# A change to a kernel

A Trainium2 kernel in raw Bass. Each change is traced through the code before it is run; then its result is given, and at the end why.

## The inputs

From the reference program:

~~~python
D_MODEL = 1024
BATCH = 1
SEQ = 128
DEPTH = 2
DEC_BATCH = 1
DEC_SEQ = 256
PAST_LEN = 128
GRID_W = 64
MIX_W = D_MODEL
NA_HEADS = 8
NA_HD = MIX_W // 2 // NA_HEADS
NA_W = NA_HEADS * NA_HD
NA_KH = 8
NA_KW = 16
NA_QCB = 16
NA_KCB = 32
CTX_QBLK = 128
GDN_HEADS = 4
GDN_DK = MIX_W // 2 // GDN_HEADS
GDN_DV = GDN_DK
GDN_W = GDN_HEADS * GDN_DV
CONV_K = 5
GDN_CHUNK = 64
ROPE_BASE = 10000.0
N_GROUPS = 4
EXP_PER_GROUP = 4
N_EXPERTS = N_GROUPS * EXP_PER_GROUP
TOP_K = 2
EXPERT_FF = D_MODEL // 2
EPS = 1e-6
N_IN = 3 * NA_W + 4 * GDN_W + 4 * GDN_HEADS
SPLITS = (NA_W, 2 * NA_W, 3 * NA_W, 3 * NA_W + 3 * GDN_W, 3 * NA_W + 4 * GDN_W, 3 * NA_W + 4 * GDN_W + 2 * GDN_HEADS)
kernel_name = "hybrid_na_gdn_hmoe_diffusion_step"
F32 = jnp.float32
~~~

The reference program's inputs, by name, type and shape:

~~~text
x_prompt: float32 [1, 128, 1024]
x_sample: float32 [1, 256, 1024]
c: float32 [1, 1024]
cache_k: float32 [1, 2, 128, 8, 64]
cache_v: float32 [1, 2, 128, 8, 64]
state_ssm: float32 [1, 2, 2, 4, 128, 128]
c_ctx: float32 [1024]
ada_w: float32 [2, 1024, 6144]
ada_b: float32 [2, 6144]
norm1_g: float32 [2, 1024]
norm2_g: float32 [2, 1024]
w_in: float32 [2, 1024, 3600]
w_out: float32 [2, 1024, 1024]
na_qn_g: float32 [2, 64]
na_kn_g: float32 [2, 64]
na_rpb: float32 [2, 8, 15, 31]
gdn_conv_w: float32 [2, 5, 1536]
gdn_a_log: float32 [2, 2, 4]
gdn_dt_bias: float32 [2, 2, 4]
gdn_norm_g: float32 [2, 128]
moe_w_rg: float32 [2, 1024, 4]
moe_b_rg: float32 [2, 4]
moe_w_re: float32 [2, 1024, 16]
moe_b_re: float32 [2, 16]
moe_w1: float32 [2, 16, 1024, 512]
moe_w3: float32 [2, 16, 1024, 512]
moe_w2: float32 [2, 16, 512, 1024]
~~~

## The kernel

This version passes the check below. Parts that the changes do not touch are left out, as marked.

~~~python
from contextlib import ExitStack
import concourse.bass as bass
import numpy as np
from concourse import mybir
ALU = mybir.AluOpType
ACT = mybir.ActivationFunctionType
F32 = mybir.dt.float32
BF16 = mybir.dt.bfloat16
I32 = mybir.dt.int32
U32 = mybir.dt.uint32
AX = mybir.AxisListType.X
P = 128
D = 1024
KC = D // P
CTX, LAT, PAST = 128, 256, 128
TOK = CTX + LAT
TILES = TOK // P
STREAM = [0, 1, 1]
DEPTH = 2
HEADS, HD = 8, 64
GRID_W, ROWS, NA_KW = 64, LAT // 64, 16
RPB_H, RPB_W = 15, 31
GH, GD = 4, 128
CONV = 5
N_IN = 3600
BA = 4 * GH
EXPERTS, GROUPS, PER = 16, 4, 4
FF = 512
EPS = 1e-6
BIG = 1.0e30
SLAB = 4096
N_ADA, N_WIN, N_OUT, N_MOE = 12, 7, 2, 3 * EXPERTS
# ... lines 33 to 39 stand in the diff
N_SMALL = 3 * DEPTH + 7
N_SCRAP = 920
LEVELS = 7
def constants():
    t = np.arange(P)
    parts = {
        "ident": np.eye(P),
        "ones": np.ones((P, P)),
        "le": t[:, None] <= t[None, :],
        "ge": t[:, None] >= t[None, :],
        "gt": t[:, None] > t[None, :],
        "lt": t[:, None] < t[None, :],
    }
    levels = np.zeros((P, 2, LEVELS, P))
    for level in range(LEVELS):
        half = 1 << level
        block, upper = t // (2 * half), (t // half) % 2
        same = block[:, None] == block[None, :]
        levels[:, 0, level] = same & (upper[:, None] == 0) & (upper[None, :] == 1)
        levels[:, 1, level] = same & (upper[:, None] == 1) & (upper[None, :] == 0)
    parts["levels"] = levels
    half = GD // 2
    freq = (10000.0 ** (-np.arange(0, half, 2, dtype=np.float32) / np.float32(half))).astype(np.float32)
    tok = np.arange(LAT)
    cos, sin = np.zeros((P, 2, 2, 32), np.float32), np.zeros((P, 2, 2, 32), np.float32)
    for tile in range(2):
        for axis, pos in enumerate((tok // GRID_W, tok % GRID_W)):
            ang = pos[tile * P:(tile + 1) * P].astype(np.float32)[:, None] * freq
            cos[:, tile, axis], sin[:, tile, axis] = np.cos(ang), np.sin(ang)
    parts["cos"], parts["sin"] = cos, sin
    col = GRID_W - 1 - t % GRID_W
    parts["flip"] = (t[:, None] // GRID_W == t[None] // GRID_W) & (col[:, None] == t[None] % GRID_W)
    start = np.clip(col - NA_KW // 2, 0, GRID_W - NA_KW)
    kcol = np.arange(GRID_W)
    inside = (kcol[None] >= start[:, None]) & (kcol[None] < start[:, None] + NA_KW)
    parts["window"] = np.broadcast_to(np.where(inside, 0.0, -BIG)[:, None], (P, ROWS, GRID_W))
    parts["first"] = np.broadcast_to(4.0 - np.arange(4), (P, 4))
    parts["row0"] = np.broadcast_to(np.arange(EXPERTS) * 1.0, (P, EXPERTS))
    parts["slot"] = np.broadcast_to(t.astype(np.float64), (P, P))
    parts["tokid"] = np.stack([np.stack([t, np.full(P, tile)], 1) for tile in range(TILES)], 1)
    parts["eps"] = np.full((P, 1), EPS)
    at, where, cols = 0, {}, []
    for name, a in parts.items():
        a = np.asarray(a, np.float32)
        where[name] = (at, a.shape[1:])
        cols.append(a.reshape(P, -1))
        at += cols[-1].shape[1]
    return where, np.ascontiguousarray(np.concatenate(cols, 1))
def pre_slabs():
    out = []
    for l in range(DEPTH):
        ada = [("ada", l, i) for i in range(EARLY, N_ADA)]
        if l + 1 < DEPTH:
            ada += [("ada", l + 1, i) for i in range(EARLY)]
        first = [("ada", 0, i) for i in range(EARLY)] if l == 0 else []
        out.append(first + [("win", l, j) for j in range(N_WIN)] + ada + [("wout", l, j) for j in range(N_OUT)])
    return out
# ... lines 97 to 106 stand in the diff
            made += 1
            if now[-1][1] == KC - 1:
                break
        products.append(now)
        for s, k in now:
            if k == KC - 1:
                rows_at[point + 1].append(s)
                cols_at[point + 2].append(s)
    assert not todo
    return list(zip(products, rows_at, cols_at))
class Counts:
    def __init__(self):
        self.seen = {}
    def __call__(self, sem, more=1):
        self.seen[sem.name] = self.seen.get(sem.name, 0) + more
        return self.seen[sem.name]
def over(ap, n):
    return ap.unsqueeze(2).broadcast_to([ap.shape[0], ap.shape[1], n])
def heads(ap, n):
    return ap.unsqueeze(1).broadcast_to([ap.shape[0], n, ap.shape[1]])
def flat(a):
    return a.rearrange("p h n -> p (h n)")
def program(nc, x_prompt, x_sample, c, cache_k, cache_v, state_ssm, c_ctx, ada_w, ada_b, norm1_g,
            norm2_g, w_in, w_out, na_qn_g, na_kn_g, na_rpb, gdn_conv_w, gdn_a_log, gdn_dt_bias,
            gdn_norm_g, moe_w_rg, moe_b_rg, moe_w_re, moe_b_re, moe_w1, moe_w3, moe_w2, tables,
            y_prompt, y_sample, new_k, new_v, new_state, where, debug=None, CAP=P):
    OVER = (TOK + CAP - 1) // CAP - 1
    ctx = ExitStack()
    with ctx:
        def sb(name, shape, dt=F32):
            return ctx.enter_context(nc.sbuf_tensor(name, shape, dt))
        def sem(name):
            return ctx.enter_context(nc.semaphore(name))
        bank = [ctx.enter_context(nc.psum_tensor(f"bank{i}", [P, 512], F32)) for i in range(8)]
        tok_dram = nc.dram_tensor("tok_dram", [TOK, D], F32, kind="Internal").ap()
        expert_dram = nc.dram_tensor("expert_dram", [(1 + OVER) * EXPERTS * CAP, D], F32, kind="Internal").ap()
        const = sb("const", list(tables.shape))
        ring = sb("ring", [P, PRE_SLOTS, SLAB])
        x = sb("x", [P, TILES, D])
        hT = sb("hT", [P, KC, TOK])
        cols = sb("cols", [P, 3, P])
# ... lines 148 to 209 left out
        state = [take(512).rearrange("p (h n) -> p h n", h=GH) for _ in range(2)]
# ... lines 211 to 254 left out
        for_dve, dve_emptied = sem("for_dve"), sem("dve_emptied")
# ... lines 256 to 290 left out
        state_in = sem("state_in")
        state_out = sem("state_out")
# ... lines 293 to 330 left out
        job = {}
        block = ctx.enter_context(nc.Block())
        @block.tensor
        def _(pe):
            n = Counts()
            jobs = {"dve": 0, "act": 0, "ada": 0}
            def dve_bank(*name):
# ... lines 338 to 340 left out
                if b >= 3:
                    pe.wait_ge(dve_emptied, b - 2)
# ... lines 343 to 388 left out
            for l in range(DEPTH):
                plan = mixing_plan([name for name in PRE[l][EARLY if l == 0 else 0:] if name[0] == "ada"])
                def point(p):
                    products, _, cols_ = plan[p]
                    for slab in cols_:
                        ada_cols(slab)
                    for slab, k in products:
                        ada_product(slab, k)
# ... lines 397 to 416 left out
                def tile_in(which, t):
                    pe.wait_ge(dve_emptied, job["norm", l, which, t, 0])
# ... lines 419 to 484 left out
                    pe.wait_ge(act_emptied, job["score", l, u])
                    b = act_bank("probs", l, u)
                    for q in range(1 if t == 0 else 3):
                        last = tr(b[:, q * P:(q + 1) * P], p_sb[:, u % 2, q * P:(q + 1) * P])
                    last.then_inc(for_act, 1)
                def weigh(u):
                    t, h = units[u]
                    pe.wait_ge(act_emptied, job["probs", l, u])
                    if h == 0 and (t or l):
                        pe.wait_ge(o_na_ready, 3 * l + t)
                    values = [v_sb[:, 0, :]] if t == 0 else [v_sb[:, 1, :], v_sb[:, 2, :], v_past]
                    for q, v in enumerate(values):
                        last = mm(bank[7][:, h * HD:(h + 1) * HD], pT[:, u % 2, q * P:(q + 1) * P],
                                  v[:, h * HD:(h + 1) * HD], q == 0, q == len(values) - 1)
                    last.then_inc(pv_done, 1)
                def mixed_cols(ready, src, *name):
                    pe.wait_ge(ready, n(ready))
                    tr4(act_bank(*name), src).then_inc(for_act, 1)
                pe.wait_ge(act_emptied, job["past", l])
                score(0)
                score(1)
                for u in range(len(units)):
                    probs_cols(u)
                    if u > 2 and u % 8 == 2:
                        mixed_cols(o_na_ready, o_na, "o_na", l, u // 8 - 1)
                    if u:
                        weigh(u - 1)
                    if u + 2 < len(units):
                        score(u + 2)
                    point(u)
                weigh(len(units) - 1)
                mixed_cols(o_na_ready, o_na, "o_na", l, 2)
                pe.wait_ge(gates_ready, l + 1)
                pe.wait_ge(gq_normed, 3 * l + 3)
                for step in range(3):
                    chunks = CHUNKS[step]
                    for d in range(2):
                        t = chunks[d]
                        b = dve_bank("gsum", l, step, d)
                        mm(b[:, 0:4], tab(("le", "ge")[d]), decay[:, t, 4 * d:4 * d + 4])
                        mm(b[:, 4:8], ones, decay[:, t, 4 * d:4 * d + 4]).then_inc(for_dve, 1)
# ... lines 526 to 531 stand in the diff
                        for m, src in enumerate((gb[d][2], gq[:, t, 1], gq[:, t, 0], gb[d][4])):
                            b = act_bank("gT", l, step, d, m)
                            for h in range(GH):
                                last = tr(b[:, h * P:(h + 1) * P], src[:, h, :])
                            last.then_inc(for_act, 1)
                    for d in range(2):
                        pe.wait_ge(act_emptied, job["gT", l, step, d, 3])
                        for name, rhs in (("qk", gb[d][9]), ("kk", gb[d][8])):
                            b = dve_bank(name, l, step, d)
# ... lines 541 to 552 stand in the diff
                            pe.wait_ge(lvl_ready, n(lvl_ready))
                            pe.wait_ge(dve_emptied, job[(*before, d)])
                            b = act_bank("at", l, step, level, d)
# ... lines 556 to 562 stand in the diff
                                b = dve_bank("tat", l, step, level, d)
                                for h in range(GH):
                                    last = mm(b[:, h * P:(h + 1) * P], gb[d][4][:, h, :], gb[d][1][:, h, :])
                                last.then_inc(for_dve, 1)
                            b = dve_bank("tu", l, step, level, d)
# ... lines 568 to 574 stand in the diff
                        pe.wait_ge(dve_emptied, job["tu", l, step, LEVELS - 1, d])
                        b = act_bank("wT", l, step, d)
                        for h in range(GH):
                            last = mm(b[:, h * P:(h + 1) * P], gb[d][3][:, h, :], gb[d][4][:, h, :])
# ... lines 579 to 584 stand in the diff
                        if step == 0:
                            pe.wait_ge(state_zero, 2 * l + d + 1)
                        elif step == 1:
                            pe.wait_ge(state_in, 32 * (l + 1))
                        else:
                            pe.wait_ge(dve_emptied, job["kv", l, 1, d])
                        b = dve_bank("vnew", l, step, d)
                        for h in range(GH):
# ... lines 593 to 598 stand in the diff
                        for h in range(GH):
                            mm(b[:, h * P:(h + 1) * P], gb[d][5][:, h, :], state[d][:, h, :], True, False)
                            last = mm(b[:, h * P:(h + 1) * P], gb[d][9][:, h, :], gb[d][0][:, h, :], False, True)
                        last.then_inc(for_dve, 1)
                        b = dve_bank("kv", l, step, d)
                        for h in range(GH):
                            last = mm(b[:, h * P:(h + 1) * P], gb[d][6][:, h, :], gb[d][0][:, h, :])
                        last.then_inc(for_dve, 1)
                pe.wait_ge(og_ready, 2 * l + 2)
                tr4(act_bank("og", l, 1), flat(gb[0][10])).then_inc(for_act, 1)
                pe.wait_ge(og2_ready, l + 1)
                tr4(act_bank("og", l, 2), flat(gb[1][10])).then_inc(for_act, 1)
                for j in range(N_OUT):
                    arrived(pe, "wout", l, j)
                    w = wide(pre_slot["wout", l, j])
                    for t in range(TILES):
                        if j == 0:
                            pe.wait_ge(act_emptied, job["og", l, t])
                        b = dve_bank("wout", l, j, t)
                        for k in range(KC):
                            last = mm(b[:], hT[:, k, t * P:(t + 1) * P], w[:, k, :], k == 0, k == KC - 1)
                        last.then_inc(for_dve, 1)
                    slab_job["wout", l, j] = ("dve", jobs["dve"])
                transposed_norm(2, 0, 2)
                pe.wait_ge(ada_taken, jobs["ada"])
                def logits(t):
                    tile_in(2, t)
                    for k in range(KC):
                        last = mm(bank[3][:, t * 20:(t + 1) * 20], hT[:, k, t * P:(t + 1) * P], w_rt[:, l, k, :],
                                  k == 0, k == KC - 1)
                    last.then_inc(logits_full, 1)
                logits(0)
                logits(1)
                transposed_norm(2, 2, 3)
                logits(2)
                for t in range(TILES):
                    for half in range(2):
                        b = act_bank("tok", l, t, half)
                        for q in range(4):
                            last = tr(b[:, q * P:(q + 1) * P], hT[:, 4 * half + q, t * P:(t + 1) * P])
                        last.then_inc(for_act, 1)
# ... lines 640 to 710 left out
                pe.wait_ge(dve_emptied, jobs["dve"])
# ... lines 712 to 721 left out
        def _(sp):
# ... lines 723 to 809 left out
            sp.wait_ge(state_out, 32 * DEPTH)
# ... lines 811 to 813 left out
        def _(act):
# ... lines 815 to 837 left out
            act.wait_ge(dve_emptied, job["cols",])
# ... lines 839 to 859 left out
            for l in range(DEPTH):
# ... lines 861 to 923 left out
                f(gabs, gabs, ACT.Ln, bias=one)
                f(beta, ba[:, :, 0:8], ACT.Exp, scale=-1.0)
                f(ea, gate_c[:, l, 0, :], ACT.Exp).then_inc(gates_e, 1)
                def probs(u):
                    t, h = divmod(u, HEADS)
                    keys = CTX if t == 0 else LAT + PAST
                    b = filled("score", l, u)
                    act.wait_ge(s_ready, 24 * l + u + 1)
                    f(p_sb[:, u % 2, 0:keys], b[:, 0:keys], ACT.Exp, bias=neg_max[:, t, h:h + 1],
                      accum_out=row_sum[:, t, h:h + 1]).then_inc(act_emptied, 1)
                def probs_T(u):
                    keys = CTX if u < HEADS else LAT + PAST
                    b = filled("probs", l, u)
                    if l or u >= 2:
                        act.wait_ge(pv_done, 24 * l + u - 1)
                    f(pT[:, u % 2, 0:keys], b[:, 0:keys]).then_inc(act_emptied, 1)
                def mixed_T(name, t, k0):
                    b = filled(name, l, t)
                    f(hT[:, k0:k0 + 4, t * P:(t + 1) * P], b[:].rearrange("p (k n) -> p k n", k=4)).then_inc(act_emptied, 1)
                probs(0)
                for u in range(TILES * HEADS):
                    if u + 1 < TILES * HEADS:
                        probs(u + 1)
                    probs_T(u)
                    if u in (10, 14):
                        bias_lot(2 + (u - 10) // 4)
                    if u > 2 and u % 8 == 2:
                        mixed_T("o_na", u // 8 - 1, 0)
                mixed_T("o_na", 2, 0)
                for step in range(3):
                    for d in range(2):
                        b = filled("dt", l, step, d)
                        f(flat(gb[d][1]), b[:], ACT.Exp).then_inc(act_emptied, 1)
                        act.wait_ge(gsum_ready, n(gsum_ready))
                        f(gexp[d], gsum[d], ACT.Exp).then_inc(gexp_ready, 1)
                    for d in range(2):
                        for m, dst in enumerate((8, 10, 9, 5)):
                            b = filled("gT", l, step, d, m)
                            f(flat(gb[d][dst]), b[:]).then_inc(act_emptied, 1)
                    for level in range(1, LEVELS):
# ... lines 964 to 969 stand in the diff
                        b = filled("wT", l, step, d)
                        f(flat(gb[d][8]), b[:]).then_inc(act_emptied, 1)
                    if step == 2:
                        gate_rows(l, 1)
                    for t in OUTS[step]:
                        act.wait_ge(dve_emptied, job["o", l, step, t % 2 if step else 1])
                        if step and t == 1:
                            act.wait_ge(osq_ready, 3 * l + 2)
                        for h in range(GH):
# ... lines 979 to 984 stand in the diff
                    for t in range(TILES):
                        if half:
                            act.wait_ge(x_ready, 6 * l + t + 1)
                        else:
                            act.wait_ge(x_half, 3 * l + t + 1)
                        squares(l, 2, t, half)
                modulated(l, 2, 0)
                modulated(l, 2, 1)
                modulated(l, 2, 2)
                for t in range(TILES):
                    for half in range(2):
                        b = filled("tok", l, t, half)
                        f(tok_sb[:, t, half * 512:(half + 1) * 512], b[:]).then_inc(act_emptied, 1)
                gate_rows(l, 2)
                act.wait_ge(router_x, l + 1)
                f(r_exp, r_exp, ACT.Exp).then_inc(router_e, 1)
                def run_experts(s, first):
                    def tokens_T(e, j, first_ever=False):
                        for half in range(2):
                            act.wait_ge(s["transposed"], e * 2 + half + 1)
                            if not first_ever:
                                act.wait_ge(s["b_full"], e - 1)
                            f(xT_e[:, j, 4 * half:4 * half + 4, :],
                              bank[half][:].rearrange("p (k n) -> p k n", k=4)).then_inc(s["xT"], 1)
                    def silu(e, j, first_ever=False):
                        act.wait_ge(s["a_full"], e + 1)
                        if not first_ever:
                            act.wait_ge(s["h"], e - 1)
                        f(silu_a[:, j, :], bank[2 + j][:], ACT.Silu).then_inc(s["silu"], 1)
                    def h_T(e, j):
                        act.wait_ge(s["hTp"], e + 1)
                        f(hT_e[:, j, :, :], bank[0][:].rearrange("p (k n) -> p k n", k=4)).then_inc(s["hT"], 1)
                    def step(e, j, first_ever=False):
                        h_T(e - 1, 1 - j)
                        silu(e, j, first_ever)
                        tokens_T(e + 1, 1 - j)
                    tokens_T(first, 0, first == 0)
                    silu(first, 0, first == 0)
                    tokens_T(first + 1, 1, first == 0)
                    step(first + 1, 1, first == 0)
# ... lines 1025 to 1041 left out
        def _(dve):
# ... lines 1043 to 1064 left out
            vec.tensor_copy(cols[:, 2, 0:16], b[:, 256:272]).then_inc(dve_emptied, 1)
# ... lines 1066 to 1096 left out
            def ada_col(slab):
                _, layer, i = slab
                b = filled("mod_col", *slab)
                tt(mods[:, layer, 4 * i:4 * i + 4, :], b[:, 0:8].rearrange("p (q s) -> p q s", s=2),
                   over(cols[:, 0, 48 * layer + 4 * i:48 * layer + 4 * i + 4], 2), ALU.add).then_inc(dve_emptied, 1)
                if i in (3, 9):
                    dve.wait_ge(dve_emptied, job[("mod_col", *slab)])
# ... lines 1104 to 1113 left out
            for l in range(DEPTH):
                mod = mods[:, l]
                plan = mixing_plan([name for name in PRE[l][EARLY if l == 0 else 0:] if name[0] == "ada"])
                def point(p):
                    _, rows_, cols_ = plan[p]
                    for slab in cols_:
                        ada_col(slab)
                    for slab in rows_:
                        ada_row(slab)
                def modulated(which):
                    shift, scale = ((0, 1), (3, 4))[which - 1]
                    for t in range(TILES):
# ... lines 1126 to 1131 left out
                        last.then_inc(dve_emptied, 1)
# ... lines 1133 to 1139 left out
                    link(vec.reduce_sum(hss[:, j % 2, :], sq[:, j % 2, :].rearrange("p (h n) -> p h n", h=HEADS), AX))
                    inverse_root(hr[:, j % 2, :], hss[:, j % 2, :], 1.0 / HD)
                    link(tt(dst3, dst3, over(hr[:, j % 2, :], HD)))
                    stt(dst3, dst3, (HD ** -0.5, 1.0)[which], heads(head_g[:, l, which, :], HEADS),
                        ALU.mult, ALU.mult).then_inc(zn_ready, 1)
                for c in range(12):
                    acc, src = conv_acc[:, c % 2, :], conv_in[:, c % 2, :]
                    dve.wait_ge(act_emptied, job["conv", l, c])
                    if c >= 2:
                        dve.wait_ge(for_act, job["conv_back", l, c - 2])
                    for tap in range(CONV):
                        w = cols[:, 1, 60 * l + 12 * tap + c:60 * l + 12 * tap + c + 1]
                        if tap == 0:
                            link(ts(acc, src[:, 0:CO], w))
                        elif tap < CONV - 1:
                            link(stt(acc, src[:, tap:tap + CO], w, acc, ALU.mult, ALU.add))
                        else:
                            stt(acc, src[:, tap:tap + CO], w, acc, ALU.mult, ALU.add).then_inc(conv_ready, 1)
                b = filled("ba", l)
                vec.tensor_copy(ba, b[:, 0:48].rearrange("p (t n) -> p t n", t=TILES)).then_inc(dve_emptied, 1)
                dve.wait_ge(dve_emptied, job["ba", l])
                link(tt(ga, ba[:, :, 8:16], heads(gate_c[:, l, 1, :], TILES), ALU.add))
                stt(gabs, ga, -1.0, ga, ALU.mult, ALU.max).then_inc(gates_x, 1)
                link(ts(ga, ga, 0.0, op0=ALU.max))
                dve.wait_ge(gates_e, l + 1)
                link(tt(ga, ga, gabs, ALU.add))
                link(stt(decay, ga, -1.0, heads(ea, TILES), ALU.mult, ALU.mult))
                link(ts(beta, beta, 1.0, op0=ALU.add))
                vec.reciprocal(beta, beta).then_inc(gates_ready, 1)
                def maxima(u):
                    t, h = divmod(u, HEADS)
                    keys = CTX if t == 0 else LAT + PAST
                    dve.wait_ge(for_act, job["score", l, u])
                    b = bank[4 + (job["score", l, u] - 1) % 3]
                    vec.tensor_reduce(neg_max[:, t, h:h + 1], b[:, 0:keys], AX, ALU.max, negate=True).then_inc(s_ready, 1)
                def outputs(t):
                    dve.wait_ge(pv_done, 24 * l + 8 * (t + 1))
                    if t:
                        dve.wait_ge(for_act, job["o_na", l, t - 1])
                    link(vec.reciprocal(row_sum[:, t, :], row_sum[:, t, :]))
                    tt(o_na.rearrange("p (h n) -> p h n", h=HEADS), bank[7][:].rearrange("p (h n) -> p h n", h=HEADS),
                       over(row_sum[:, t, :], HD)).then_inc(o_na_ready, 1)
                for u in range(TILES * HEADS):
                    maxima(u)
                    if u > 8 and u % 8 == 1:
                        outputs(u // 8 - 1)
                    if u in NORM_AT:
                        t = NORM_AT.index(u)
                        dve.wait_ge(sq_ready, 3 * l + t + 1)
                        link(vec.reduce_sum(qss[:, t, :], sq8, AX))
                        inverse_root(qr[:, t, :], qss[:, t, :], 1.0)
                        ts(qr[:, t, 0:4], qr[:, t, 0:4], GD ** -0.5).then_inc(qr_ready, 1)
                    if u >= 2:
                        point(u - 2)
                point(22)
                point(23)
                outputs(2)
                def gated(t, dst):
                    acc = o_acc[:, max(t - 1, 0), :]
                    acc3 = acc.rearrange("p (h n) -> p h n", h=GH)
                    link(tt(acc3, acc3, over(orr[:, t, :], GD)))
                    tt(dst, acc, zg[:, t, :]).then_inc(og_ready, 1)
                def gated_output(t, dst):
                    dve.wait_ge(osq_ready, 3 * l + t + 1)
                    dve.wait_ge(zg_scaled, 3 * l + 3)
                    inverse_root(orr[:, t, :], oss[:, t, :], 1.0 / GD)
                    gated(t, dst)
                incl = [tab("le"), tab("ge")]
                dve.wait_ge(for_act, job["o_na", l, 2])
                dve.wait_ge(gates_ready, l + 1)
                dve.wait_ge(gq_normed, 3 * l + 3)
                for step in range(3):
                    for d in range(2):
                        b = filled("gsum", l, step, d)
                        vec.tensor_copy(gsum[d][:, 0:8], b[:, 0:8]).then_inc(dve_emptied, 1)
                        dve.wait_ge(dve_emptied, job["gsum", l, step, d])
                        tt(gsum[d][:, 8:12], gsum[d][:, 4:8], gsum[d][:, 0:4], ALU.subtract).then_inc(gsum_ready, 1)
                    for d in range(2):
                        t = CHUNKS[step][d]
                        q_, k_ = gq[:, t, 0], gq[:, t, 1]
                        bt = over(beta[:, t, 4 * d:4 * d + 4], GD)
                        dve.wait_ge(gexp_ready, 6 * l + 2 * step + d + 1)
                        tt(gb[d][4], q_, over(gexp[d][:, 0:4], GD))
                        link(tt(gb[d][2], k_, bt))
# ... lines 1224 to 1241 stand in the diff
                            else:
                                dve.wait_ge(dve_emptied, job["tu", l, step, level - 1, d])
                            for name, dst in ((("tat", 2),) if level < LEVELS - 1 else ()) + (("tu", 4),):
# ... lines 1245 to 1256 stand in the diff
                        b = filled("o", l, step, d)
                        if (step, d) in ((0, 0), (1, 0), (1, 1)):
                            vec.tensor_copy(acc, b[:]).then_inc(dve_emptied, 1)
                        else:
                            dve.wait_ge(dve_emptied, job["o", l, step, d] - 1)
                            tt(acc, acc, b[:], ALU.add).then_inc(dve_emptied, 1)
                        b = filled("kv", l, step, d)
                        for h in range(GH):
                            last = stt(state[d][:, h, :], state[d][:, h, :], gexp[d][:, 4 + h:5 + h],
                                       b[:, h * P:(h + 1) * P], ALU.mult, ALU.add)
                        last.then_inc(dve_emptied, 1)
                dve.wait_ge(osq_ready, 3 * l + 3)
                inverse_root(flat(orr[:, 1:3, :]), flat(oss[:, 1:3, :]), 1.0 / GD, orr_ready)
                gated(1, flat(gb[0][10]))
                dve.wait_ge(act_emptied, job["gate", l, 1, 1, 1])
                for j in range(N_OUT):
                    for t in range(TILES):
                        b = filled("wout", l, j, t)
                        if j or t == 2:
                            dve.wait_ge(x_half, 3 * l + min(3 * j + t - 1, 3))
                        if (j, t) == (1, 2):
                            dve.wait_ge(x_ready, 6 * l + 1)
                        part = x[:, t, j * 512:(j + 1) * 512]
                        tt(silu_a[:, (3 * j + t) % 2, :], b[:], gate1[STREAM[t]][:, j * 512:(j + 1) * 512]).then_inc(dve_emptied, 1)
                        dve.wait_ge(dve_emptied, job["wout", l, j, t])
                        tt(part, part, silu_a[:, (3 * j + t) % 2, :], ALU.add).then_inc(x_ready if j else x_half, 1)
                        if j:
                            token_scales(l, 2, t, t + 1)
                modulated(2)
                dve.wait_ge(logits_full, 3 * l + 3)
                link(tt(lg, bank[3][:, 0:60].rearrange("p (t n) -> p t n", t=TILES), heads(b_rt[:, l, :], TILES), ALU.add))
                def best(one_hot, top, values):
                    link(vec.reduce_max(top, values, AX))
                    link(tt(one_hot, values, over(top, 4), ALU.is_equal))
                    link(tt(one_hot, one_hot, heads(tab("first"), TILES)))
                    link(vec.reduce_max(t3, one_hot, AX))
                    link(tt(one_hot, one_hot, over(t3, 4), ALU.is_equal))
                best(oh_g, m_g, lg[:, :, 0:4])
                lg16 = lg[:, :, 4:20].rearrange("p t (g j) -> p t g j", g=4)
                t16v = t16.rearrange("p t (g j) -> p t g j", g=4)
# ... lines 1297 to 1311 left out
                stt(place, b[:, 0:48].rearrange("p (t n) -> p t n", t=TILES), 1.0, chosen, ALU.add,
                    ALU.mult).then_inc(dve_emptied, 1)
                dve.wait_ge(dve_emptied, job["place", l])
# ... lines 1315 to 1392 left out
        def _(pool):
# ... lines 1394 to 1401 left out
            for l in range(DEPTH):
# ... lines 1403 to 1434 left out
                        ins = tt(x2, turn[:, 2], turn[:, 0], ALU.add)
                    ins.then_inc(gq_normed, 1)
                    pool.wait_ge(gq_normed, 3 * l + t + 1)
                    if t + 1 < TILES:
                        squared(t + 1)
                mask_bias(0)
                mask_bias(1)
                pool.wait_ge(act_emptied, job["conv_back", l, 11])
                squared(0)
                for t in range(TILES):
                    pool.wait_ge(act_emptied, job["win", l, 6, t])
                    zg_t = zg[:, t, :].rearrange("p (h n) -> p h n", h=GH)
                    tt(zg_t, zg_t, heads(gdn_g[:, l, :], GH)).then_inc(zg_scaled, 1)
                lengths_and_turn(0)
                lengths_and_turn(1)
                mask_bias(2)
                mask_bias(3)
                lengths_and_turn(2)
                pool.wait_ge(for_act, job["o_na", l, 2])
                for d in range(2):
                    gp.memset(state[d], 0.0).then_inc(state_zero, 1)
                pool.wait_ge(gates_ready, l + 1)
                incl = [tab("le"), tab("ge")]
                for step in range(3):
                    for d in range(2):
                        t = CHUNKS[step][d]
                        if step:
                            pool.wait_ge(for_dve, job["kv", l, step - 1, d])
                        tt(gb[d][0], heads(incl[d], GH), over(decay[:, t, 4 * d:4 * d + 4], P)).then_inc(decay_rhs, 1)
                    for d in range(2):
                        t = CHUNKS[step][d]
                        tt(gb[d][7], gq[:, t, 2], over(beta[:, t, 4 * d:4 * d + 4], GD))
                        pool.wait_ge(gexp_ready, 6 * l + 2 * step + d + 1)
                        tt(gb[d][6], gq[:, t, 1], over(gexp[d][:, 8:12], GD)).then_inc(pool_scaled, 1)
                    for level in range(LEVELS):
                        for d in range(2):
                            if level == 0:
                                pool.wait_ge(dve_emptied, job["kk", l, step, d])
                            elif level == 1:
                                pool.wait_ge(dve_emptied, job["t0", l, step, d])
# ... lines 1475 to 1487 stand in the diff
                tt(flat(gb[1][10]), o_acc[:, 1, :], zg[:, 2, :]).then_inc(og2_ready, 1)
                for t in range(TILES):
                    pool.wait_ge(act_emptied, job["tok", l, t, 1])
                    pool.dma_start(tok_dram[t * P:(t + 1) * P, :], tok_sb[:, t, :]).then_inc(tok_stored, 16)
                pool.wait_ge(tok_stored, 48 * (l + 1))
                def run_experts(s, first):
                    pool.wait_ge(s["list_taken"], first // 4 + 1)
                    def gather(e, rel, j, first_ever=False):
                        if not first_ever:
                            pool.wait_ge(s["transposed"], e * 2 - 2)
                        gp.tensor_copy(idx_now[:, j:j + 1], idx[:, bass.ds(rel, 1)]).then_inc(s["idx_copied"], 1)
                        pool.wait_ge(s["idx_copied"], e + 1)
                        pool.sem_inc(s["gathering"])
                        pool.indirect_dma_start(
                            out=x_e[:, j, :], out_offset=None, in_=tok_dram,
                            in_offset=bass.IndirectOffsetOnAxis(ap=idx_now[:, j:j + 1], axis=0)).then_inc(s["gathered"][j], 16)
                    gather(first, 0, 0, first == 0)
                    gather(first + 1, 1, 1, first == 0)
                    pool.wait_ge(s["list_taken"], first // 4 + 4)
                    with pool.Fori(1, EXPERTS // 2) as i:
                        gather(i * 2 + first, i * 2, 0)
                        gather(i * 2 + (first + 1), i * 2 + 1, 1)
                run_experts(es, l * EXPERTS)
                for b in range(2):
                    pool.wait_ge(es["y_stored"][b], 16 * (l + 1) * EXPERTS // 2)
                def gather_rows(rows_):
                    for t in range(TILES):
                        for c_, dst in enumerate((y_first, y_second)):
                            pool.indirect_dma_start(
                                out=dst[:, t, :], out_offset=None, in_=expert_dram[0:rows_, :],
                                in_offset=bass.IndirectOffsetOnAxis(ap=idx_row[:, t, c_:c_ + 1], axis=0)
                            ).then_inc(y_in[t], 16)
                pool.wait_ge(counted, l + 1)
                top = pool.value_load(most[0:1, 0:1])
                with pool.If(top > CAP):
                    for again in range(OVER):
                        run_experts(spare[l], again * EXPERTS)
                    for b in range(2):
                        pool.wait_ge(spare[l]["y_stored"][b], 16 * OVER * EXPERTS // 2)
                    gather_rows((1 + OVER) * EXPERTS * CAP)
                with pool.If(top < CAP + 1):
# ... lines 1529 to 1532 left out
_INS = ["x_prompt", "x_sample", "c", "cache_k", "cache_v", "state_ssm", "c_ctx", "ada_w", "ada_b", "norm1_g",
# ... lines 1534 to 1554 left out
~~~

## The check

Each version is built for the chip and then run in the instruction-level simulator with its race detector on. The run must end, and the outputs must be finite and agree with the reference within bounds. A version can fail by a data race, a semaphore race, a deadlock, NaN or inf, wrong values, a read of memory that it has not written, or a refusal by the build. The simulator fills memory that was never written with NaN and refuses most reads of bytes that still belong to an earlier tile.

## Change 1, to the kernel above

~~~diff
--- before.py
+++ after.py
@@ -33,7 +33,9 @@
 EARLY = 4
 PRE_SLOTS = 5
 MOE_SLOTS = [1, 2, 3, 5, 4, 0]
-POINTS = 24 + 3 * 12
+STEP_WEIGHTS = [3.0, 2.0, 1.0] + 12 * [0.6] + [1.0, 1.0]
+WEIGHTS = 24 * [1.1] + 3 * STEP_WEIGHTS
+POINTS = len(WEIGHTS)
 NORM_AT = [2, 9, 16]
 CHUNKS = [(0, 0), (1, 2), (2, 1)]
 OUTS = [[0], [], [2, 1]]
@@ -97,10 +99,10 @@
 def mixing_plan(slabs):
     products, rows_at, cols_at = [], [[] for _ in range(POINTS)], [[] for _ in range(POINTS)]
     todo = [(s, k) for s in slabs for k in range(KC)]
-    late = (len(todo) - 24) / (POINTS - 24 - 3)
+    share = len(todo) / sum(WEIGHTS[:-4])
     due, made = 0.0, 0
     for point in range(POINTS):
-        due += 1.0 if point < 24 else late
+        due += share * WEIGHTS[point]
         now = []
         while todo and made < due - 1e-6:
             now.append(todo.pop(0))
@@ -526,6 +528,8 @@
                         pe.wait_ge(decay_rhs, n(decay_rhs))
                         b = act_bank("dt", l, step, d)
                         mm(b[:], tab(("gt", "lt")[d]), flat(gb[d][0])).then_inc(for_act, 1)
+                    first_point = 24 + 17 * step
+                    point(first_point)
                     for d in range(2):
                         t = chunks[d]
                         pe.wait_ge(gdn_scaled, n(gdn_scaled))
@@ -541,12 +545,14 @@
                             for h in range(GH):
                                 last = mm(b[:, h * P:(h + 1) * P], gb[d][10][:, h, :], rhs[:, h, :])
                             last.then_inc(for_dve, 1)
+                    point(first_point + 1)
                     for d in range(2):
                         pe.wait_ge(lvl_ready, n(lvl_ready))
                         b = dve_bank("t0", l, step, d)
                         for h in range(GH):
                             last = tr(b[:, h * P:(h + 1) * P], gb[d][0][:, h, :])
                         last.then_inc(for_dve, 1)
+                    point(first_point + 2)
                     for level in range(1, LEVELS):
                         before = ("t0", l, step) if level == 1 else ("tu", l, step, level - 1)
                         for d in range(2):
@@ -556,7 +562,7 @@
                             for h in range(GH):
                                 last = mm(b[:, h * P:(h + 1) * P], gb[d][0][:, h, :], gb[d][2][:, h, :])
                             last.then_inc(for_act, 1)
-                        point(24 + 12 * step + 2 * (level - 1))
+                        point(first_point + 1 + 2 * level)
                         for d in range(2):
                             pe.wait_ge(act_emptied, job["at", l, step, level, d])
                             if level < LEVELS - 1:
@@ -568,7 +574,7 @@
                             for h in range(GH):
                                 last = mm(b[:, h * P:(h + 1) * P], gb[d][1][:, h, :], gb[d][4][:, h, :])
                             last.then_inc(for_dve, 1)
-                        point(24 + 12 * step + 2 * (level - 1) + 1)
+                        point(first_point + 2 + 2 * level)
                         if (step, level) == (1, 3):
                             mixed_cols(og_ready, flat(gq[:, 0, 0]), "og", l, 0)
                     for d in range(2):
@@ -579,6 +585,7 @@
                         last.then_inc(for_act, 1)
                     if step == 2:
                         gate_rows(1)
+                    point(first_point + 15)
                     for d in range(2):
                         pe.wait_ge(act_emptied, job["wT", l, step, d])
                         pe.wait_ge(pool_scaled, 6 * l + 2 * step + d + 1)
@@ -593,6 +600,7 @@
                             mm(b[:, h * P:(h + 1) * P], gb[d][4][:, h, :], gb[d][7][:, h, :], True, False)
                             last = mm(b[:, h * P:(h + 1) * P], gb[d][8][:, h, :], state[d][:, h, :], False, True)
                         last.then_inc(for_dve, 1)
+                    point(first_point + 16)
                     for d in range(2):
                         pe.wait_ge(dve_emptied, job["vnew", l, step, d])
                         b = dve_bank("o", l, step, d)
@@ -964,6 +972,10 @@
                         for d in range(2):
                             b = filled("at", l, step, level, d)
                             f(flat(gb[d][1]), b[:]).then_inc(act_emptied, 1)
+                        if (step, level) == (1, 2):
+                            act.wait_ge(state_out, 32 * (l + 1))
+                            for d in range(2):
+                                act.dma_start(state[d], state_ssm[0, l, d].rearrange("h k v -> k h v")).then_inc(state_in, 16)
                         if (step, level) == (1, 3):
                             mixed_T("og", 0, 4)
                     for d in range(2):
@@ -979,6 +991,10 @@
                             last = f(gq[:, 0, 1, h, :], o_acc[:, max(t - 1, 0), h * P:(h + 1) * P], ACT.Square,
                                      accum_out=oss[:, t, h:h + 1])
                         last.then_inc(osq_ready, 1)
+                    if step == 0:
+                        for d in range(2):
+                            act.wait_ge(dve_emptied, job["kv", l, 0, d])
+                            act.dma_start(new_state[0, l, d].rearrange("h k v -> k h v"), state[d]).then_inc(state_out, 16)
                 for t in (1, 2):
                     mixed_T("og", t, 4)
                 for half in range(2):
@@ -1224,18 +1240,22 @@
                         stt(gb[d][3], gb[d][2], -1.0, over(gexp[d][:, 0:4], GD), ALU.mult, ALU.mult).then_inc(gdn_scaled, 1)
                         dve.wait_ge(act_emptied, job["dt", l, step, d])
                         link(tt(gb[d][1], gb[d][1], heads(incl[d], GH)))
+                    first_point = 24 + 17 * step
+                    point(first_point)
                     for d in range(2):
                         for name, dst in (("qk", 9), ("kk", 10)):
                             b = filled(name, l, step, d)
                             tt(gb[d][dst], b[:].rearrange("p (h n) -> p h n", h=GH), gb[d][1]).then_inc(dve_emptied, 1)
+                    point(first_point + 1)
                     for d in range(2):
                         dve.wait_ge(lvl_ready, 42 * l + 14 * step + d + 1)
                         tt(gb[d][4], heads(ident, GH), gb[d][0], ALU.subtract)
                         b = filled("t0", l, step, d)
                         tt(gb[d][2], heads(ident, GH), b[:].rearrange("p (h n) -> p h n", h=GH),
                            ALU.subtract).then_inc(dve_emptied, 1)
+                    point(first_point + 2)
                     for level in range(1, LEVELS):
-                        point(24 + 12 * step + 2 * (level - 1))
+                        point(first_point + 1 + 2 * level)
                         for d in range(2):
                             if level == 1:
                                 dve.wait_ge(dve_emptied, job["t0", l, step, d])
@@ -1245,12 +1265,14 @@
                                 b = filled(name, l, step, level, d)
                                 tt(gb[d][dst], gb[d][dst], b[:].rearrange("p (h n) -> p h n", h=GH),
                                    ALU.subtract).then_inc(dve_emptied, 1)
-                        point(24 + 12 * step + 2 * (level - 1) + 1)
+                        point(first_point + 2 + 2 * level)
                         if (step, level) == (1, 1):
                             gated_output(0, flat(gq[:, 0, 0]))
+                    point(first_point + 15)
                     for d in range(2):
                         b = filled("vnew", l, step, d)
                         vec.tensor_copy(flat(gb[d][0]), b[:]).then_inc(dve_emptied, 1)
+                    point(first_point + 16)
                     for d in range(2):
                         t = CHUNKS[step][d]
                         acc = o_acc[:, max(t - 1, 0), :]
@@ -1475,13 +1497,6 @@
                             else:
                                 pool.wait_ge(for_act, job["at", l, step, level - 1, d])
                             tt(gb[d][0], gb[d][10], heads(tab("levels")[:, d, level, :], GH)).then_inc(lvl_ready, 1)
-                    if step == 0:
-                        for d in range(2):
-                            pool.wait_ge(dve_emptied, job["kv", l, 0, d])
-                            pool.dma_start(new_state[0, l, d].rearrange("h k v -> k h v"), state[d]).then_inc(state_out, 16)
-                        pool.wait_ge(state_out, 32 * (l + 1))
-                        for d in range(2):
-                            pool.dma_start(state[d], state_ssm[0, l, d].rearrange("h k v -> k h v")).then_inc(state_in, 16)
                 pool.wait_ge(orr_ready, l + 1)
                 acc3 = o_acc[:, 1, :].rearrange("p (h n) -> p h n", h=GH)
                 link(tt(acc3, acc3, over(orr[:, 2, :], GD)))
~~~

### Trace

1. Hunks in order.
   - (a) POINTS goes from 60 to `len(WEIGHTS)` = 24+3*17 = 75.
   - (b) `mixing_plan` takes its pace from `share * WEIGHTS[point]`; the first 24 points lose their 1.0.
   - (c) PE calls `point(first_point)`, +1, +2, `+1+2*level`, `+2+2*level`, +15 and +16.
   - (d) ACT at (1,2) waits `state_out`, then loads `state[d]` with `state_in`.
   - (e) ACT at step 0 waits `job["kv", l, 0, d]` and stores `new_state`.
   - (f) DVE gets the same point calls as PE.
   - (g) Pool loses both DMAs and their waits.

2. Point indices. Within a step, levels 1..6 give 3,5,..,13 and 4,6,..,14, so 0,1,2,3..14,15,16 covers all 17 entries once. Step 2 ends at 24+34+16 = 74. Both engines use the same formulas.

3. Does the plan finish inside its lists? The WEIGHTS sum is 26.4 + 3*15.2 = 72.0. The last four are 0.6, 0.6, 1.0, 1.0, so `sum(WEIGHTS[:-4])` = 68.8. Layer 0 has 8+4 = 12 ada slabs, 96 products; layer 1 has 64. The due total reaches 96 at point 70, and rounding is far below the 1e-6 margin. The last row is then at 71 and the last column at 72, below 75. The `assert not todo` holds.

4. Bank order inside the GDN steps. PE: gsum, dt, point(0), qk/kk, point(1), t0, point(2), at, point(3), tat/tu, point(4), ..., wT, point(15), vnew, point(16), o, kv. DVE: gsum, point(0), qk/kk, point(1), t0, point(2), point(3), tat/tu, point(4), ..., point(15), vnew, point(16), o, kv. Every DVE bank job comes in PE order. What DVE needs before each of these points, such as `act_emptied` of dt or the vnew bank, rests on PE work issued before PE's same point. No cycle appears here.

5. State DMAs. ACT's store waits for kv of step 0 for each d, so the state is written. The load waits `state_out` 32*(l+1), both stores at 16 each, the full count that the Trainium skill's DMA page requires. PE waits `state_in` 32*(l+1) before vnew of step 1, and DVE's kv update follows PE through the kv bank. ACT at step 0 waits on PE's kv, for which PE's printed lines ask nothing later of ACT. ACT can start plain DMAs. Pool's next write to `gb[d][0]` still has its own wait on `for_dve` kv. This move closes.

6. The attention phase, where the pace changed. Old pace: 1.0 per point, so slabs ended at points 7, 15 and 23 and their rows fell at 8, 16 and 24. New layer 0 pace: 96/68.8*1.1 = 1.5349 per point.
   - Due at points 0..4: 1.53, 3.07, 4.60, 6.14, 7.67, giving made 2, 4, 5, 7, 8. Slab 0 ends at point 4, its row is at 5, and slab 1 begins at 5.
   - Point 9: due 15.35, made 16. Slab 1 ends, row at 10.
   - Point 14: due 23.02, made 24. Slab 2 ends, row at 15, and slab 3 begins at PE's point(15), where due is 24.56.

7. What does a new slab's first product need? The bodies of `ada_product` and `ada_row` are left out. The printed lines fix the banks: DVE jobs rotate over three (`if b >= 3` waits `b - 2`), ACT jobs use `bank[4 + (...) % 3]`, pv has `bank[7]`, and bank 3 takes the logits only after `pe.wait_ge(ada_taken, jobs["ada"])`. That points to bank 3 as the single ada accumulator. A new group's first matmul overwrites it, so PE has to hold until the preceding row is taken. The rows are taken in DVE's `for slab in rows_: ada_row(slab)`. Thus PE's point(p) with a new slab waits for DVE's point(p) when the previous slab ended at p-1.

8. Can DVE reach point(p) while PE stands at point(p)? DVE calls `point(u - 2)` at the end of iteration u, after `maxima(u)` and possibly `outputs`. `maxima(u)` needs score(u), which PE issues in iteration u-2 before its point(u-2). At p = 5 DVE is in u = 7 with no `outputs`, and at p = 10 in u = 12 with none. Both close.

9. p = 15: DVE is in u = 17. The test `u > 8 and u % 8 == 1` is true, so `outputs(1)` runs before `point(15)`. It waits `pv_done` >= 24*0 + 8*2 = 16. PE raises `pv_done` once per `weigh`, and the sixteenth is `weigh(15)`. PE's loop at u does `weigh(u - 1)`, then `score(u + 2)`, then `point(u)`, so `weigh(15)` stands in iteration 16, after `point(15)`. At PE's point(15) `pv_done` is at most 15.

10. The loop closes: PE at point(15) waits for slab 2's row to leave bank 3; DVE takes it only in point(15), behind `outputs(1)`; that waits for `weigh(15)`, behind PE's point(15). ACT and Pool cannot supply either increment.

11. Did the old plan escape this? Its slab 1 ended at point 15 itself, so slab 2 began at point 16, with DVE in u = 18 after `outputs(1)`, whose `weigh(15)` PE had already issued. For `outputs(0)` (DVE u = 9, point 7), the old slab 0 ended at 7 and the next began at 8. The old pace of exactly 1.0 kept clear of both spots.

12. Layer 1 as a cross-check: 64/68.8*1.1 = 1.0233. Point 6 has due 7.163, so made 8: slab 0 ends at 6 and its row is at 7. Point 7 has due 8.19 and starts slab 1. DVE's point(7) is in u = 9 behind `outputs(0)`, which waits `pv_done` 32, that is `weigh(7)` in PE iteration 8. The same cycle would form again.

13. Weighing. State DMAs, bank order and plan bounds close. The one open link is the omitted `ada_product`; a second accumulator area would break the cycle, but the bank map and the `ada_taken` wait before the logits speak for a single one. With that wait the stop is certain on every schedule, in layer 0 at unit 15. Without any such wait, slab 3 would overwrite an unread row. The forecast is a deadlock.

Verdict before the run: it deadlocks (chance of passing: 14 in 100).

### Result

The version deadlocked.

~~~text
DeadlockException: Deadlock detected!
simulate(): machine quiescent with 21 timeline(s) still parked — deadlock:
  core 0 I-12230: parked on SemWait { wait: SyncWait { sync_type: semaphore, id: 115, ant_name: Some("for_act"), wait_mode: sem_ge_imm, wait_value: Some(97), wait_reg: None }, receive_overhead_ns: 35 }
  core 0 I-6615: parked on SemWait { wait: SyncWait { sync_type: semaphore, id: 109, ant_name: Some("ada_full"), wait_mode: sem_ge_imm, wait_value: Some(8), wait_reg: None }, receive_overhead_ns: 0 }
  core 0 I-722: parked on SemWait { wait: SyncWait { sync_type: semaphore, id: 110, ant_name: Some("ada_taken"), wait_mode: sem_ge_imm, wait_value: Some(7), wait_reg: None }, receive_overhead_ns: 29 }
[cut]
~~~

## Trying a fix

Step 10 found this fault. The parked wait ada_taken at 7 fits EARLY's four slabs plus mixing slabs 0 to 2; ada_full at 8 would need slab 3. No pv_done wait stands before the cut. A repair can free DVE's row from outputs, for layer 1 (step 12) as well.

~~~diff
--- before.py
+++ after.py
@@ -1198,4 +1198,6 @@
                 for u in range(TILES * HEADS):
                     maxima(u)
+                    if u >= 2:
+                        point(u - 2)
                     if u > 8 and u % 8 == 1:
                         outputs(u // 8 - 1)
@@ -1206,6 +1208,4 @@
                         inverse_root(qr[:, t, :], qss[:, t, :], 1.0)
                         ts(qr[:, t, 0:4], qr[:, t, 0:4], GD ** -0.5).then_inc(qr_ready, 1)
-                    if u >= 2:
-                        point(u - 2)
                 point(22)
                 point(23)
~~~

DVE's point(15) now needs only maxima(17), whose score PE issues before its own point(15); point(7) in layer 1 closes likewise. outputs(1) then follows with weigh(15) free to run. No bank job or count changes, since outputs takes no DVE bank. The risk is that qr_ready now comes behind a point, and that the denser points or the moved state DMAs hide a second fault in the GDN steps. Those orders closed when traced, so a pass is likely. Chance of passing: 80 in 100.

The patched version passed the check.

The pass bears out the cycle through `outputs`: with DVE's row taken first, PE's wait can be met. Layer 1's spot at `point(7)` runs clean through the same two edits. The patch cures the fault and keeps the new pace and the moved state DMAs. It gives up `outputs` and the norm work running ahead of a point's row. The tail already had `point(23)` before `outputs(2)`. The patched version was not run on a chip.

## Why change 1 failed

The rule is the code's own semaphore waits: a wait may not stand, in its engine's order, ahead of work that the awaited increment depends on. Before the change, one product per attention point protected these lines: slabs began at points 8 and 16, after `weigh(7)` and `weigh(15)`. The waits hold on a chip too: the Trainium skill's page "Debugging Trainium Hangs" lists unsatisfiable semaphore waits as a cause, so a chip would likely hang.

The trace in hindsight. The forecast of a deadlock was right. Steps 9 and 10 decided it, and both hold. Recounting steps 6 and 12 gives the same sums and slab ends. Step 3 is one point late at its end: in layer 0 the due total is 95.16 at point 69, so the 96th product is already made there, and the last row is at 70 and the last column at 71. The plan still fits its lists.

Step 7 inferred a single ada accumulator from the bank map, because `ada_product` and `ada_row` are left out. The parked `ada_taken` wait and the passing patch support that PE waits for the previous row, but they do not show which bank is used. Step 12's second cycle, in layer 1, was never reached in the failing run. The patched version has the same pace there, but takes `point(7)` before `outputs(0)`, so that cycle is gone too.

To carry over. When a change re-paces work interleaved into two engines' loops, recompute at which trip each handover falls. Then check that the consumer, up to the handover itself, waits for nothing the producer issues after its own blocked point; a wait that stands behind the handover, as in the patched `outputs`, closes no such cycle.
